# Re-partition of the kernel tail: finer pieces of the last down projection, and the final norm's scaling spread over GpSimd, ScalarE and VectorE

A Trainium2 kernel in raw Bass, reviewed for correctness before it was run.

## The reference

~~~python
import jax, jax.numpy as jnp
from jax import lax
import numpy as np
D_MODEL = 1024
BATCH = 1
SEQ = 256
DEPTH = 2
ATT_HEADS = 4
D_ATT = D_MODEL // 2
ATT_DV = D_ATT // ATT_HEADS
ATT_DK = ATT_DV // 2
CC_CH = D_MODEL // 4
CC_GROUPS = 4
CC_K = 31
SC_CH = D_MODEL // 4
SC_K = 3
D_MIX = D_ATT + CC_CH + SC_CH
Q_COLS = ATT_HEADS * 2 * ATT_DK
K_COLS = ATT_HEADS * 2 * ATT_DK
V_COLS = ATT_HEADS * ATT_DV
CC_COLS = 2 * CC_CH
SC_COLS = 3 * SC_CH
D_IN = Q_COLS + K_COLS + V_COLS + CC_COLS + SC_COLS
D_FF = ((8 * D_MODEL // 3 + 255) // 256) * 256
MEM_LEN = 256
XA_HEADS = 4
XA_HD = D_MODEL // XA_HEADS
Q_BLOCK = 128
EPS = 1e-6
kernel_name = "hymba_style_diffattn_conformer_shortconv_hybrid"
def rms_norm(x, g):
    xf = x.astype(jnp.float32)
    y = xf * lax.rsqrt(jnp.mean(xf * xf, axis=-1, keepdims=True) + EPS)
    return (y * g.astype(jnp.float32)).astype(x.dtype)
def layer_norm(x, g, b):
    xf = x.astype(jnp.float32)
    mu = jnp.mean(xf, axis=-1, keepdims=True)
    var = jnp.mean(jnp.square(xf - mu), axis=-1, keepdims=True)
    y = (xf - mu) * lax.rsqrt(var + EPS)
    return (y * g.astype(jnp.float32) + b.astype(jnp.float32)).astype(x.dtype)
def swiglu(h, w_gate, w_up, w_down):
    return (jax.nn.silu(h @ w_gate) * (h @ w_up)) @ w_down
def causal_depthwise_conv(u, w):
    k_w, c = w.shape
    return lax.conv_general_dilated(
        u, w[:, None, :].astype(u.dtype), window_strides=(1,), padding=[(k_w - 1, 0)],
        dimension_numbers=("NWC", "WIO", "NWC"), feature_group_count=c)
def diff_attention(q, k, v, lam, slopes):
    b, t = q.shape[0], q.shape[1]
    n_blocks = t // Q_BLOCK
    kpos = jnp.arange(t)
    scale = ATT_DK ** -0.5
    def block(i):
        start = i * Q_BLOCK
        qb = lax.dynamic_slice_in_dim(q, start, Q_BLOCK, axis=1)
        s = jnp.einsum("bqhcd,bkhcd->bhcqk", qb, k).astype(jnp.float32) * scale
        dist = (start + jnp.arange(Q_BLOCK))[:, None] - kpos[None, :]
        bias = -slopes[:, None, None] * dist.astype(jnp.float32)[None]
        s = jnp.where((dist >= 0)[None, None, None], s + bias[None, :, None], -jnp.inf)
        p = jax.nn.softmax(s, axis=-1)
        a = p[:, :, 0] - lam * p[:, :, 1]
        return jnp.einsum("bhqk,bkhd->bqhd", a.astype(v.dtype), v)
    out = lax.map(block, jnp.arange(n_blocks))
    return jnp.moveaxis(out, 0, 1).reshape(b, t, ATT_HEADS, ATT_DV)
def setup_inputs(seed: int = 0) -> dict:
    key = jax.random.key(seed)
    ks = iter(jax.random.split(key, 40))
    def nrm(shape, scale):
        return jax.random.normal(next(ks), shape, jnp.float32) * scale
    def gain(shape):
        return 1.0 + nrm(shape, 0.02)
    L, D, F = DEPTH, D_MODEL, D_FF
    return {
        "x": nrm((BATCH, SEQ, D), 1.0),
        "mem": nrm((BATCH, MEM_LEN, D), 1.0),
        "ffn1_norm": gain((L, D)),
        "ffn1_w_gate": nrm((L, D, F), D ** -0.5),
        "ffn1_w_up": nrm((L, D, F), D ** -0.5),
        "ffn1_w_down": nrm((L, F, D), F ** -0.5),
        "mix_norm": gain((L, D)),
        "w_in": nrm((L, D, D_IN), D ** -0.5),
        "lam_q1": nrm((L, ATT_DK), 0.1),
        "lam_k1": nrm((L, ATT_DK), 0.1),
        "lam_q2": nrm((L, ATT_DK), 0.1),
        "lam_k2": nrm((L, ATT_DK), 0.1),
        "diff_subln": gain((L, ATT_DV)),
        "cc_dw": nrm((L, CC_K, CC_CH), CC_K ** -0.5),
        "cc_dw_b": nrm((L, CC_CH), 0.01),
        "cc_ln_g": gain((L, CC_CH)),
        "cc_ln_b": nrm((L, CC_CH), 0.01),
        "sc_dw": nrm((L, SC_K, SC_CH), SC_K ** -0.5),
        "w_out": nrm((L, D_MIX, D), D_MIX ** -0.5),
        "xa_norm": gain((L, D)),
        "mem_norm": gain((L, D)),
        "xa_wq": nrm((L, D, XA_HEADS * XA_HD), D ** -0.5),
        "xa_wkv": nrm((L, D, 2 * XA_HEADS * XA_HD), D ** -0.5),
        "xa_wo": nrm((L, XA_HEADS * XA_HD, D), D ** -0.5),
        "ffn2_norm": gain((L, D)),
        "ffn2_w_gate": nrm((L, D, F), D ** -0.5),
        "ffn2_w_up": nrm((L, D, F), D ** -0.5),
        "ffn2_w_down": nrm((L, F, D), F ** -0.5),
        "final_norm": gain((D,)),
    }
def reference(x, mem, ffn1_norm, ffn1_w_gate, ffn1_w_up, ffn1_w_down, mix_norm, w_in,
              lam_q1, lam_k1, lam_q2, lam_k2, diff_subln, cc_dw, cc_dw_b, cc_ln_g, cc_ln_b,
              sc_dw, w_out, xa_norm, mem_norm, xa_wq, xa_wkv, xa_wo, ffn2_norm, ffn2_w_gate,
              ffn2_w_up, ffn2_w_down, final_norm):
    b, t, _ = x.shape
    slopes = 2.0 ** (-8.0 * jnp.arange(1, ATT_HEADS + 1, dtype=jnp.float32) / ATT_HEADS)
    for l in range(DEPTH):
        x = x + 0.5 * swiglu(rms_norm(x, ffn1_norm[l]), ffn1_w_gate[l], ffn1_w_up[l], ffn1_w_down[l])
        z = rms_norm(x, mix_norm[l]) @ w_in[l]
        zq, zk, zv, zc, zs = jnp.split(
            z, np.cumsum([Q_COLS, K_COLS, V_COLS, CC_COLS])[:].tolist(), axis=-1)
        lam_init = 0.8 - 0.6 * float(np.exp(-0.3 * l))
        lam = (jnp.exp(jnp.sum(lam_q1[l].astype(jnp.float32) * lam_k1[l].astype(jnp.float32)))
               - jnp.exp(jnp.sum(lam_q2[l].astype(jnp.float32) * lam_k2[l].astype(jnp.float32)))
               + lam_init)
        q = zq.reshape(b, t, ATT_HEADS, 2, ATT_DK)
        k = zk.reshape(b, t, ATT_HEADS, 2, ATT_DK)
        v = zv.reshape(b, t, ATT_HEADS, ATT_DV)
        o_att = diff_attention(q, k, v, lam, slopes)
        o_att = (rms_norm(o_att, diff_subln[l]) * (1.0 - lam_init)).reshape(b, t, D_ATT)
        ca, cg = jnp.split(zc, 2, axis=-1)
        u = ca * jax.nn.sigmoid(cg)
        u = causal_depthwise_conv(u, cc_dw[l]) + cc_dw_b[l]
        o_cc = jax.nn.silu(layer_norm(u, cc_ln_g[l], cc_ln_b[l]))
        gb, gc, hs = jnp.split(zs, 3, axis=-1)
        o_sc = gb * causal_depthwise_conv(gc * hs, sc_dw[l])
        x = x + jnp.concatenate([o_att, o_cc, o_sc], axis=-1) @ w_out[l]
        hq = (rms_norm(x, xa_norm[l]) @ xa_wq[l]).reshape(b, t, XA_HEADS, XA_HD)
        kv = rms_norm(mem, mem_norm[l]) @ xa_wkv[l]
        mk, mv = jnp.split(kv.reshape(b, MEM_LEN, 2, XA_HEADS, XA_HD), 2, axis=2)
        mk, mv = mk[:, :, 0], mv[:, :, 0]
        s = jnp.einsum("bqhd,bmhd->bhqm", hq, mk).astype(jnp.float32) * (XA_HD ** -0.5)
        p = jax.nn.softmax(s, axis=-1).astype(mv.dtype)
        o = jnp.einsum("bhqm,bmhd->bqhd", p, mv).reshape(b, t, XA_HEADS * XA_HD)
        x = x + o @ xa_wo[l]
        x = x + 0.5 * swiglu(rms_norm(x, ffn2_norm[l]), ffn2_w_gate[l], ffn2_w_up[l], ffn2_w_down[l])
    return rms_norm(x, final_norm)
_drawn_inputs = setup_inputs
def setup_inputs(seed=0):
    import zlib
    import numpy as np
    out = dict(_drawn_inputs(seed))
    spreads = {}
    factors = {'ffn1_norm': 3.739,
     'lam_q1': 3.103,
     'lam_k2': 2.801,
     'diff_subln': 4.854,
     'cc_dw_b': 7.347,
     'cc_ln_g': 6.607,
     'cc_ln_b': 8.0,
     'xa_norm': 8.0,
     'mem_norm': 8.0,
     'ffn2_norm': 6.05,
     'final_norm': 2.745}
    for name, (base, spread) in spreads.items():
        noise = np.random.default_rng([zlib.crc32(name.encode()), seed]).standard_normal(out[name].shape)
        drawn = base * np.exp(spread * noise) if base else spread * noise
        out[name] = __import__('jax').numpy.asarray(drawn.astype(out[name].dtype))
    for name, factor in factors.items():
        out[name] = (out[name] * factor).astype(out[name].dtype)
    return out
~~~

## The kernel before

This version passed the check below.

Parts that the change does not touch are left out, as marked.

~~~python
from contextlib import ExitStack
import concourse.bass as bass
from concourse import mybir
F32 = mybir.dt.float32
F32R = mybir.dt.float32r
BF16 = mybir.dt.bfloat16
ALU = mybir.AluOpType
ACT = mybir.ActivationFunctionType
AX_X = mybir.AxisListType.X
P = 128
EPS = 1e-6
NORMS = ("ffn1_norm", "mix_norm", "xa_norm", "ffn2_norm", "mem_norm")
D, T, L, F = 1024, 256, 2, 2816
HEADS, DK, DV = 4, 64, 128
CC, KC, KS = 256, 31, 3
XH, XD = 4, 256
KD = D // P
TT = T // P
N = 512
CF = P
STEPS = F // CF
LAST = STEPS - 1
BLOCK = 2048
RING = 3 * BLOCK
LOADS = 16
SLOTS_H = 4
OUT_ORDER = (3, 2, 0, 1)
AHEAD = 0
PIECES = ((0, 4),)
FFN_BLOCKS = 3 * STEPS
MIDDLE = 11 + 8 + 4 + 4 + 4
NB = 2 * FFN_BLOCKS + MIDDLE
NIN, NKV, NOUT, NQ, NO = 13, 8, 4, 6, 4
X_PARTS = ((0, 1), (1, 2), (2, 4), (4, 6), (6, 8))
# ... lines 35 to 63 left out
RING_BLOCKS = [((l,) + name, width) for l in range(L) for name, width in layer_blocks(l)]
INDEX = {name: i for i, (name, width) in enumerate(RING_BLOCKS)}
def ring_places():
    place, before, at = [], [], 0
    for i, (_, w) in enumerate(RING_BLOCKS):
        at = 0 if at + w > RING else at
        same = [j for j in range(i) if place[j] < at + w and at < place[j] + RING_BLOCKS[j][1]]
        place.append(at)
        before.append(max(same) + 1 if same else 0)
        at += w
    return place, before
PLACE, BEFORE = ring_places()
TRANSFERS = [2 if (name[1] == "q" and name[2] >= 4) or (name[1] == "in" and name[2] in (7, 8)) else 1 for name, _ in RING_BLOCKS]
def landed(i):
    return 16 * sum(TRANSFERS[j] for j in range(i % LOADS, i + 1, LOADS))
A_PAIR = (1, 0, 2, 3)
A_CC, A_SC, A_ATT = 0, 2, 4
C_GAIN = 0
C_SUB = C_GAIN + 8 * len(NORMS)
C_CCW = C_SUB + 1
C_CCB = C_CCW + 2 * KC
C_LNG = C_CCB + 2
C_LNB = C_LNG + 2
C_SCW = C_LNB + 2
C_LAM = C_SCW + 2 * KS
C_INIT = C_LAM + 4 * DK
C_REST = C_INIT + 1
NPAR = C_REST + 1
K_ID = 0
K_MEAN = K_ID + P
K_DIST = K_MEAN + P
NCONST = K_DIST + TT * T
MASKED = 1e30
# ... lines 97 to 106 left out
def hymba_kernel(nc, x_d, mem_d, memT_d, w_d, par_d, const_d, fin_d, out_d):
    ctx = ExitStack()
    with ctx:
        def sb(name, shape, dt=F32):
            return ctx.enter_context(nc.sbuf_tensor(name, shape, dt))
        def sem(name):
            return ctx.enter_context(nc.semaphore(name))
        def overlay(first, second):
            with nc.sbuf_tensor(*first) as early:
                pass
            return early, ctx.enter_context(nc.sbuf_tensor(*second))
        def signals(name, events):
            return Signals(sem(name), events)
        w_raw = sb("w_raw", [P, RING])
        w_hi = sb("w_hi", [P, RING], F32R)
        w_lo = sb("w_lo", [P, RING], F32R)
        x = sb("x", [P, TT, D])
        a = sb("a", [P, KD, 2, T], F32R)
        a_hi, a_lo = a[:, :, 0, :], a[:, :, 1, :]
        m_hi = sb("m_hi", [P, KD, T], F32R)
        m_lo = sb("m_lo", [P, KD, T], F32R)
        hT_hi = sb("hT_hi", [P, SLOTS_H, T], F32R)
        hT_lo = sb("hT_lo", [P, SLOTS_H, T], F32R)
        const = sb("const", [P, NCONST])
        ident = const[:, K_ID:K_ID + P]
        mean_w = const[:, K_MEAN:K_MEAN + P]
        par = sb("par", [P, NPAR])
        half = sb("half", [P, 8])
        ssf = sb("ssf", [P, 4])
        fbias = sb("fbias", [P, 2])
        froot = sb("froot", [P, 2])
        over_dv = sb("over_dv", [P, 8])
        eps = sb("eps", [P, 8])
        ssq = sb("ssq", [P, 2, TT])
        var = sb("var", [P, TT])
        rinv = sb("rinv", [P, TT])
        ssm = sb("ssm", [P, TT])
        rmem = sb("rmem", [P, TT])
        junk = sb("junk", [P, D], BF16)
        zqk, vx_lo = overlay(("zqk", [P, 2, TT, N], F32), ("vx_lo", [P, TT, D], F32R))
        qk_hi = sb("qk_hi", [P, 2 * HEADS, T], F32R)
        mean_r = sb("mean_r", [P, P], F32R)
        hq_hi, hq_lo = m_hi, m_lo
        p_hi, p_lo = hT_hi, hT_lo
        scratch = zqk[:, :, :, :].rearrange("p a t n -> p (a t n)")
        tail = scratch[:, 0:2 * T].rearrange("p (b t) -> p b t", b=2)
        gu = scratch[:, 2 * T:4 * T].rearrange("p (b t) -> p b t", b=2)
# ... lines 154 to 199 left out
        gsub = sb("gsub", [P, 1])
        fing = gbc[:, :, :].rearrange("p t n -> p (t n)")
        y = vx
        qk_lo = vx_hi[:, :, :].rearrange("p w (h t) -> p (w h) t", h=HEADS)
        GG = ctx.enter_context(nc.psum_tensor("G", [P, 4, N], F32))
        G = [GG[:, i, :] for i in range(4)]
        DD = ctx.enter_context(nc.psum_tensor("D", [P, 4, N], F32))
        DB = [DD[:, i, :] for i in range(4)]
# ... lines 208 to 248 left out
        s_end = sem("last_x_updated")
        s_sqr = sem("last_squares_ready")
        s_bias = sem("last_bias_ready")
        s_root = sem("last_root_ready")
        s_recip = sem("last_rinv_ready")
        s_gained = sem("x_times_final_gain")
        s_fin = [sem(f"final_ready{i}") for i in range(4)]
        s_mhi = sem("mem_hi_ready")
        s_mlo = sem("mem_lo_ready")
# ... lines 258 to 268 left out
        xa_act = signals("xa_act", "hq0 hq1 exp0 exp1 hq2 pT0 hq3 pT1 oT0 oT1 exp2 exp3 pT2 pT3 oT2 oT3".split())
        xa_dve = signals("xa_dve", "hq0 hq1 max0 p0 max1 p1 pT0 hq2 hq3 pT1 oT0 max2 oT1 p2 max3 p3 pT2 pT3 oT2 oT3".split())
        SCALE = DK ** -0.5
        XSCALE = XD ** -0.5
        GROUPS = ((0, 0, 4), (1, 0, 2), (1, 2, 2))
        SLOPES = [2.0 ** (-8.0 * (h + 1) / HEADS) for h in range(HEADS)]
        def part(i):
            return slice(PLACE[i], PLACE[i] + RING_BLOCKS[i][1])
        def heads(l, stage):
            return [i for i, ((bl, bs, n), _) in enumerate(RING_BLOCKS)
                    if (bl, bs) == (l, stage) and (n in (0, 1, 2, 3) if stage in ("in", "q") else n[0] == "gu" and n[1] < 2)]
        def after_ffn(l, f):
            return heads(l, "in") if f == 0 else heads(l + 1, "ffn1") if l + 1 < L else []
        def last_of(l, stage):
            n = {"ffn1": ("last",), "ffn2": ("last",), "out": NOUT - 1, "o": NO - 1}[stage]
            return INDEX[l, stage, n]
        LAST_STAGES = ("ffn1", "out", "o", "ffn2")
        FACTORS = (0.5, 1.0, 1.0, 0.5)
        ENDS = ((0, 0, N), (0, N, D), (1, 0, N), (1, N, D))
        def gu_end(l, f, c):
            ks = head_parts(4 * l + 3 * f)[-1] if c < 2 else late_parts(l, f, c)[-1]
            return INDEX[l, f"ffn{f + 1}", ("gu", c) + ks] + 1
        def chunk(l, f, c):
            return 2 * STEPS * l + STEPS * f + c + 1
        def gain(norm, k):
            c = C_GAIN + 8 * NORMS.index(norm) + k
            return par[:, c:c + 1]
        def col(c):
            return par[:, c:c + 1]
        def tok(t):
            return slice(t * P, (t + 1) * P)
        def xT(k, q):
            if q == 0:
                return DB[k % 4][:, k // 4 * T:(k // 4 + 1) * T]
            bank, c = (G[2], DB[0], DB[2])[k // 2 if k < 4 else 2], (k - 4) // 2 if k > 5 else 0
            if k % 2:
                bank = (G[3], DB[1], DB[3])[k // 2 if k < 4 else 2]
            return bank[:, c * T:(c + 1) * T]
        STORED = ((0, 0, N), (0, N, D), (1, 0, 3 * P), (1, 3 * P, D))
        def x_columns(p):
            return slice(P * X_PARTS[p][0], P * X_PARTS[p][1])
        def x_landed(p):
            return 32 if p == 0 else 16
        def load_first_x(engine, t):
            engine.dma_start(x[:, t, x_columns(0)], x_d[tok(t), x_columns(0)]).then_inc(s_x[0], 16)
        def load_x(engine, p):
            w = x_columns(p)
            engine.dma_start(x[:, :, w], x_d[:, w].rearrange("(t p) n -> p t n", p=P)).then_inc(s_x[p], 16)
        def kv_banks(ch):
            return DB[2:4] if ch % 2 == 0 else G[0:2]
        def pair(bank):
            return bank[:, :].rearrange("p (k t) -> p k t", k=2)
        HQ = (GG[:, 0:2, :], GG[:, 2:4, :], DD[:, 0:2, :], DD[:, 2:4, :])
        XA_S = G
        XA_PT = (G[2], G[3], G[0], G[1])
        XA_O = G
        S_BANKS = (DD[:, 0:2, :], GG[:, 0:2, :], GG[:, 2:4, :])
        Q_BANKS = (GG[:, 2:4, :], GG[:, 0:2, :])
        AT, PV = DB[0], DB[1]
        MEAN, VAR = G[2], G[3]
        block = ctx.enter_context(nc.Block())
        @block.sync
        def _(sp):
            def source(i):
                (l, stage, n), w = RING_BLOCKS[i]
                if stage == "in" and n in (7, 8):
                    at = l * NB + FFN_BLOCKS + 5
                    return w_d[at:at + 2].rearrange("a p (k c) -> a p k c", k=4)[:, :, :, (n - 7) * T:(n - 6) * T]
                if stage == "q" and n >= 4:
                    at = l * NB + FFN_BLOCKS + 23 + 2
                    return w_d[at:at + 2].rearrange("a p (k c) -> a p k c", k=4)[:, :, :, (n - 4) * T:(n - 3) * T]
# ... lines 340 to 376 left out
            for i, ((l, stage, n), _) in enumerate(RING_BLOCKS):
# ... lines 378 to 388 left out
                if (l, stage, n) == (0, "ffn1", ("down", 5)):
                    sp.dma_start(vx[:, :, :], mem_d.rearrange("(t p) n -> p t n", p=P)).then_inc(s_mem, 16)
                if (stage, n) == ("ffn2", ("down", 4)) and l + 1 < L:
                    load_par(l + 1)
            sp.dma_start(fing, fin_d).then_inc(s_fing, 16)
            for i in (0, 1, 3):
                t, lo, hi = STORED[i]
                sp.wait_ge(s_fin[i], 1)
                sp.dma_start(out_d[tok(t), lo:hi], y[:, t, lo:hi]).then_inc(s_out, 16)
            sp.wait_ge(s_out, 2 * 16 * TT)
        @block.gpsimd
        def _(pool):
            def rsqrt(out, mean_sq, v, n):
                nc.gpsimd.tensor_tensor(v, mean_sq, eps[:, 0:n], ALU.add)
                pool.drain()
                return nc.gpsimd.tensor_tensor(out, v, half[:, 0:n], ALU.pow)
            nc.gpsimd.memset(ident, 1.0)
            pool.drain()
            nc.gpsimd.affine_select(ident, ident, [[-1, P]], ALU.is_equal, 0.0, base=0, channel_multiplier=1
                                    ).then_inc(s_id, 1)
            nc.gpsimd.memset(half[:, :], -0.5)
            nc.gpsimd.memset(over_dv[:, :], 1.0 / DV)
            nc.gpsimd.memset(root[:, :], 0.5)
            nc.gpsimd.memset(per_root[:, :], SCALE)
            for h in range(HEADS):
                nc.gpsimd.memset(slopes[:, h:h + 1], -SLOPES[h] / SCALE)
            nc.gpsimd.memset(u_pad[:, :, :], 0.0)
            nc.gpsimd.memset(s_pad[:, :, :], 0.0)
            nc.gpsimd.memset(eps[:, :], EPS).then_inc(s_init, 1)
            pool.drain()
            def norm(l, phase):
                pool.wait_ge(s_ssq, l * 4 + phase + 1)
                if (l, phase) == (0, 0):
                    pool.wait_ge(s_first, 2)
                nc.gpsimd.tensor_tensor(var[:, :], ssq[:, 0, :], ssq[:, 1, :], ALU.add)
                pool.drain()
                rsqrt(rinv[:, :], var[:, :], var[:, :], TT).then_inc(s_rinv, 1)
            for l in range(L):
                norm(l, 0)
                pool.drain()
                if l == 0:
                    pool.wait_ge(s_ssm, 1)
                    rsqrt(rmem[:, :], ssm[:, :], var[:, :], TT).then_inc(s_rmem, 1)
                    pool.drain()
                norm(l, 1)
                pool.drain()
                nc.gpsimd.tensor_tensor(rms[:, :], var[:, :], root[:, :], ALU.pow)
                nc.gpsimd.tensor_tensor(qscale[:, :], rinv[:, :], per_root[:, :], ALU.mult)
                pool.drain()
                for t in range(TT):
                    last = nc.gpsimd.tensor_tensor(qslopes[:, t, :], slopes[:, :], rms[:, t:t + 1].to_broadcast([P, HEADS]),
                                                   ALU.mult)
                last.then_inc(att_pool.sem, att_pool.one("bias"))
                for t in range(TT):
                    squares = (att_act, att_dve)[t]
                    pool.wait_ge(squares.sem, squares.at(l, f"sso{t}"))
                    nc.gpsimd.tensor_tensor(varo[:, t, :], sso[:, t, :], over_dv[:, 0:HEADS], ALU.mult)
                    pool.drain()
                    rsqrt(ro[:, t, :], varo[:, t, :], varo[:, t, :], HEADS
                          ).then_inc(att_pool.sem, att_pool.one(f"ro{t}"))
                norm(l, 2)
                norm(l, 3)
        @block.scalar
        def _(act):
            A = nc.scalar.activation
            def split_block(i):
                if BEFORE[i]:
                    act.wait_ge(s_blk, BEFORE[i])
                act.wait_ge(w_in[i % LOADS], landed(i))
                A(w_hi[:, part(i)], w_raw[:, part(i)], ACT.Copy).then_inc(s_hi, 1)
            def split(l, stage, n):
                split_block(INDEX[l, stage, n] if stage[:3] == "ffn" else INDEX[l, stage, 0] + n)
            def a_hi_part(q, ks):
                for k in ks:
                    act.wait_ge(s_xT, 8 * q + k + 1)
                    if q == 0 and k >= 4:
                        act.wait_ge(s_alo, k - 3)
                    elif k >= 6:
                        act.wait_ge(s_alo, 8 * q + k - 1)
                    A(a_hi[:, k, :], xT(k, q), ACT.Copy, scale=gain(NORMS[q % 4], k)).then_inc(s_ahi, 1)
            def squares(q, n):
                for t in range(TT):
                    act.drain()
                    act.wait_ge(s_xup, 4 * (q - 1) + 2 * n + t + 1)
                    last = A(junk[:, 0:N], x[:, t, n * N:(n + 1) * N], ACT.Square, scale=D ** -0.5,
                             accum_out=ssq[:, n, t:t + 1])
                if n == 1:
# ... lines 476 to 481 left out
            def first_norm():
# ... lines 483 to 485 left out
                def second_tile_squares(n):
                    act.drain()
                    for p in ((0, 1, 2), (3, 4))[n]:
                        act.wait_ge(s_x[p], x_landed(p))
                    return A(junk[:, 0:N], x[:, 1, n * N:(n + 1) * N], ACT.Square, scale=D ** -0.5,
                             accum_out=ssq[:, n, 1:2])
                a_hi_part(0, range(1))
# ... lines 493 to 518 left out
            def copy_tail(l, f, c):
                act.wait_ge(s_blk, gu_end(l, f, c))
                A(tail[:, :, :], GG[:, 2 * (c % 2):2 * (c % 2) + 2, T:], ACT.Copy).then_inc(s_tail, 1)
            def silu(l, f, c):
                act.wait_ge(s_gu, chunk(l, f, c))
                A(sg[:, :], gu[:, 0, :], ACT.Silu).then_inc(s_silu, 1)
            def hidden_hi(l, f, c):
                act.wait_ge(s_h, chunk(l, f, c))
                A(hT_hi[:, c % SLOTS_H, :], hT[:, :], ACT.Copy).then_inc(s_hhi, 1)
            def broadcast(l, f):
                act.wait_ge(s_bc, 2 * l + f + 1)
                A(rinv_bc[:, :], DB[0][:, 0:T], ACT.Copy, scale=float(CC)).then_inc(s_rbc, 1)
            def memory_hi(l, k):
                act.wait_ge(s_mraw, 16 * l + 16)
                act.wait_ge(s_par, 16 * l + 16)
                A(m_hi[:, k, :], m_raw[:, k, :], ACT.Copy, scale=gain("mem_norm", k)).then_inc(s_mhi, 1)
            def memory_squares(t):
                act.drain()
# ... lines 537 to 575 left out
            def mixer(l):
# ... lines 577 to 592 left out
                if l == 0:
                    act.wait_ge(s_mbc, 1)
                    A(rmem_bc[:, :], DB[3][:, 0:T], ACT.Copy, scale=float(CC)).then_inc(s_mrbc, 1)
                split(l, "in", 7)
                act.wait_ge(s_blk, INDEX[l, "in", 0] + 6)
# ... lines 598 to 634 left out
                def exp(g):
                    t, _, n = GROUPS[g]
                    W = P * (t + 1)
# ... lines 638 to 682 left out
                act.wait_ge(conv_dve.sem, conv_dve.at(l, "acc"))
                A(a_hi[:, A_ATT:A_ATT + 2, :], acc[:, :, :], ACT.Copy).then_inc(conv_act.sem, conv_act.one("acchi"))
                act.wait_ge(att_pool.sem, att_pool.at(l, "ro0"))
                for h in range(HEADS):
# ... lines 687 to 689 left out
                act.wait_ge(conv_dve.sem, conv_dve.at(l, "sc"))
                A(a_hi[:, A_SC:A_SC + 2, :], accs[:, :, :], ACT.Copy).then_inc(conv_act.sem, conv_act.one("schi"))
                act.wait_ge(conv_dve.sem, conv_dve.at(l, "sq"))
                A(a_hi[:, A_ATT + 2:, :], sq[:, :, :], ACT.Copy).then_inc(conv_act.sem, conv_act.one("sqhi"))
                kv_hi(2)
                aT_copy(2)
# ... lines 696 to 703 left out
                act.drain()
                A(a_hi[:, A_CC:A_CC + 2, :], sq[:, :, :], ACT.Copy).then_inc(conv_act.sem, conv_act.one("cchi"))
                kv_hi(3)
                def o_hi(t):
                    act.wait_ge(att_pe.sem, att_pe.at(l, f"oT{t}"))
                    A(a_hi[:, A_ATT:, tok(t)], G[2 + t][:, :].rearrange("p (h t) -> p h t", h=HEADS), ACT.Copy,
                      scale=gsub[:, 0:1]).then_inc(att_act.sem, att_act.one(f"oT{t}"))
                split(l, "out", 2)
                o_hi(0)
# ... lines 713 to 718 left out
            def cross(l):
# ... lines 720 to 722 left out
                def hq_hi_part(h):
                    if h == 0:
                        act.wait_ge(xa_pe.sem, xa_pe.at(l, "q0"))
                    else:
                        act.wait_ge(s_blk, INDEX[l, "q", 0] + 3 + h)
                    A(hq_hi[:, 2 * h:2 * h + 2, :], HQ[h][:, :, 0:T], ACT.Copy).then_inc(xa_act.sem, xa_act.one(f"hq{h}"))
                def exp(h):
                    act.wait_ge(xa_dve.sem, xa_dve.at(l, f"max{h}"))
# ... lines 731 to 734 left out
                def pT_hi(h):
                    act.wait_ge(xa_pe.sem, xa_pe.at(l, f"pT{h}"))
                    A(p_hi[:, 2 * (h % 2):2 * (h % 2) + 2, :], pair(XA_PT[h]), ACT.Copy
                      ).then_inc(xa_act.sem, xa_act.one(f"pT{h}"))
                def oT_hi(h):
                    act.wait_ge(xa_pe.sem, xa_pe.at(l, f"pv{h}"))
                    A(a_hi[:, 2 * h:2 * h + 2, :], pair(XA_O[h]), ACT.Copy).then_inc(xa_act.sem, xa_act.one(f"oT{h}"))
                hq_hi_part(0)
                hq_hi_part(1)
# ... lines 744 to 759 left out
                oT_hi(2)
                oT_hi(3)
                for i in heads(l, "ffn2"):
                    split_block(i)
            load_first_x(act, 1)
            act.dma_start(par[:, 0:KD], par_d[0:1].rearrange("a p n -> (a p) n")[:, 0:KD]).then_inc(s_gain, 16)
            load_x(act, 1)
            load_x(act, 2)
            act.wait_ge(s_init, 1)
            A(junk[:, 0:8], eps[:, :], ACT.Silu)
            for l in range(L):
                act.wait_ge(s_gain, 16 * l + 16)
                ffn(l, 0)
                act.wait_ge(s_par, 16 * l + 16)
                mixer(l)
                cross(l)
                ffn(l, 1)
            A(junk[:, 0:8], eps[:, :], ACT.Sqrt)
            def scaled(i):
                t, lo, hi = STORED[i]
                act.wait_ge(s_recip, t + 1)
                act.wait_ge(s_gained, t + 1)
                A(y[:, t, lo:hi], y[:, t, lo:hi], ACT.Copy, scale=rinv[:, t:t + 1]).then_inc(s_fin[i], 1)
            for p, (t, lo, hi) in enumerate(ENDS):
                act.drain()
                act.wait_ge(s_end, p + 1)
                A(junk[:, lo:hi], x[:, t, lo:hi], ACT.Square, scale=D ** -0.5, accum_out=ssf[:, p:p + 1]
                  ).then_inc(s_sqr, 1)
                if p in (1, 3):
                    act.drain()
                    act.wait_ge(s_bias, t + 1)
                    A(froot[:, t:t + 1], ssf[:, p:p + 1], ACT.Sqrt, bias=fbias[:, t:t + 1]).then_inc(s_root, 1)
                if p == 2:
                    scaled(1)
            scaled(2)
            act.wait_ge(s_fin[2], 1)
            t, lo, hi = STORED[2]
            act.dma_start(out_d[tok(t), lo:hi], y[:, t, lo:hi]).then_inc(s_out, 16)
        @block.vector
        def _(dve):
            V = nc.vector
            def split_block(i):
                dve.wait_ge(s_hi, i)
                V.tensor_tensor(w_lo[:, part(i)], w_raw[:, part(i)], w_hi[:, part(i)].bitcast(F32), ALU.subtract
                                ).then_inc(s_lo, 1)
            def split(l, stage, n):
                split_block(INDEX[l, stage, n] if stage[:3] == "ffn" else INDEX[l, stage, 0] + n)
            def a_lo_part(q, ks):
                for k in ks:
                    dve.wait_ge(s_ahi, 8 * q + k + 1)
                    V.scalar_tensor_tensor(a_lo[:, k, :], xT(k, q), gain(NORMS[q % 4], k),
                                           a_hi[:, k, :].bitcast(F32), ALU.mult, ALU.subtract).then_inc(s_alo, 1)
            def x_update(n, factor):
                for t in range(TT):
                    xs = x[:, t, n * N:(n + 1) * N]
                    V.scalar_tensor_tensor(xs, DB[2 * n + t][:, :], factor, xs, ALU.mult, ALU.add
                                           ).then_inc(s_xup, 1)
            def first_half(q):
# ... lines 818 to 940 left out
            def mixer(l):
# ... lines 942 to 1035 left out
                def scores(g):
                    t, h0, n = GROUPS[g]
                    W = P * (t + 1)
# ... lines 1039 to 1054 left out
                def combine(g):
                    t, h0, n = GROUPS[g]
                    W = P * (t + 1)
# ... lines 1058 to 1148 left out
            def cross(l):
# ... lines 1150 to 1167 left out
                def normalise(h):
# ... lines 1169 to 1171 left out
                    for t in range(TT):
                        last = V.tensor_scalar(e_sb[:, h % 2, t, :], e_sb[:, h % 2, t, :], rden[:, t:t + 1], None, ALU.mult)
                    last.then_inc(xa_dve.sem, xa_dve.one(f"p{h}"))
                def pT_lo(h):
# ... lines 1176 to 1184 left out
                dve.wait_ge(s_rinv, 4 * l + 3)
                V.tensor_scalar(xs[:, :], rinv[:, :], XSCALE, None, ALU.mult)
                hq_lo_part(0)
                hq_lo_part(1)
# ... lines 1189 to 1216 left out
                split_block(heads(l, "ffn2")[3])
            lamj = v_sb[:, 0, 0:2 * DK].rearrange("p (a k) -> p a k", a=2)
            V.memset(acc[:, 0, 0:P], 0.0).then_inc(s_zero, 1)
            dve.wait_ge(s_init, 1)
            for l in range(L):
                ffn(l, 0)
                mixer(l)
                cross(l)
                ffn(l, 1)
            def update(p):
                t, lo, hi = ENDS[p]
                n = lo // N
                dve.wait_ge(s_piece, p + 1)
                V.scalar_tensor_tensor(x[:, t, lo:hi], DB[2 * n + t][:, lo - n * N:hi - n * N], 0.5, x[:, t, lo:hi],
                                       ALU.mult, ALU.add).then_inc(s_end, 1)
            def gained(t, n):
                w = slice(n * N, (n + 1) * N)
                return V.tensor_tensor(y[:, t, w], x[:, t, w], fing[:, w], ALU.mult)
            def scaled(i):
                t, lo, hi = STORED[i]
                V.tensor_scalar(y[:, t, lo:hi], y[:, t, lo:hi], rinv[:, t:t + 1], None, ALU.mult).then_inc(s_fin[i], 1)
            def inverse(t):
                dve.wait_ge(s_root, t + 1)
                V.reciprocal(rinv[:, t:t + 1], froot[:, t:t + 1]).then_inc(s_recip, 1)
                dve.drain()
            dve.wait_ge(s_fing, 16)
            update(0)
            dve.drain()
            gained(0, 0)
            dve.wait_ge(s_sqr, 1)
            V.tensor_scalar(fbias[:, 0:1], ssf[:, 0:1], EPS, None, ALU.add).then_inc(s_bias, 1)
            update(1)
            dve.drain()
            gained(0, 1).then_inc(s_gained, 1)
            update(2)
            inverse(0)
            scaled(0)
            update(3)
            dve.wait_ge(s_sqr, 3)
            V.tensor_scalar(fbias[:, 1:2], ssf[:, 2:3], EPS, None, ALU.add).then_inc(s_bias, 1)
            dve.drain()
            gained(1, 1)
            gained(1, 0).then_inc(s_gained, 1)
            inverse(1)
            scaled(3)
        @block.tensor
        def _(pe):
            M = nc.tensor.matmul
            TR = nc.tensor.transpose
            def weights(i):
                pe.wait_ge(s_lo, i + 1)
                return w_hi[:, part(i)], w_lo[:, part(i)]
            def product(out, hi, lo, whi, wlo, start, stop):
                M(out, hi, whi, start=start, stop=False)
                M(out, hi, wlo, start=False, stop=False)
                return M(out, lo, whi, start=False, stop=stop)
            def wide(l, stage, i, ahi, alo, banks, ks, cols=N, ready=None, between=None):
                whi, wlo = weights(INDEX[l, stage, i])
                for n, k in enumerate(ks):
                    if n == 2 and between is not None:
                        between()
                    if ready is not None:
                        pe.wait_ge(s_alo, ready + k + 1)
                    for t in range(TT):
                        last = product(banks[t][:, 0:cols], ahi[:, k, tok(t)], alo[:, k, tok(t)],
                                       whi[:, n * cols:(n + 1) * cols], wlo[:, n * cols:(n + 1) * cols],
                                       k == 0, k == KD - 1)
                last.then_inc(s_blk, 1)
            def tall(l, stage, i, hi, lo, banks, ks, ready=None, between=None):
                whi, wlo = weights(INDEX[l, stage, i])
                for n, k in enumerate(ks):
                    if n == len(ks) // 2 and between is not None:
                        between()
                    if ready is not None:
                        pe.wait_ge(s_alo, ready + k + 1)
                    for d in range(4):
                        out = banks[d // 2][:, d % 2 * T:(d % 2 + 1) * T]
                        w = slice(n * N + d * P, n * N + (d + 1) * P)
                        M(out, whi[:, w], hi[:, k, :], start=k == 0 and d % 2 == 0, stop=False)
                        M(out, whi[:, w], lo[:, k, :], start=False, stop=False)
                        last = M(out, wlo[:, w], hi[:, k, :], start=False, stop=k == KD - 1 and d % 2 == 1)
                last.then_inc(s_blk, 1)
            def first_down(l, stage, i, hi, lo, ks, between):
                whi, wlo = weights(INDEX[l, stage, i])
                for c in range(2):
                    for n, k in enumerate(ks):
                        w = slice(n * D + c * N, n * D + (c + 1) * N)
                        for t in range(TT):
                            last = product(DB[2 * c + t][:, :], hi[:, k, tok(t)], lo[:, k, tok(t)], whi[:, w], wlo[:, w],
                                           n == 0, False)
                    if c == 0:
                        between()
                last.then_inc(s_blk, 1)
            def down(l, stage, i, hi, lo, ks, start, between=None):
                whi, wlo = weights(INDEX[l, stage, i])
                for n, k in enumerate(ks):
                    if n == 1 and between is not None:
                        between()
                    for c in range(2):
                        w = slice(n * D + c * N, n * D + (c + 1) * N)
                        for t in range(TT):
                            last = product(DB[2 * c + t][:, :], hi[:, k, tok(t)], lo[:, k, tok(t)], whi[:, w],
                                           wlo[:, w], start and n == 0, False)
                last.then_inc(s_blk, 1)
            def last_down(q, hi, lo, ks):
                whi, wlo = weights(last_of(q // 4, LAST_STAGES[q % 4]))
                for c in range(2):
                    for n, k in enumerate(ks):
# ... lines 1325 to 1348 left out
            def first_blocks(l, q):
                for i in range(4):
                    if i == 1:
                        second_transposes(q)
                    wide(l, "in", i, a_hi, a_lo, G[0:2], range(2 * i, 2 * i + 2), ready=8 * q)
            def head_queries(whi, wlo, tiles, banks, ks, width, ready=None, between=None):
                for k in ks:
                    if ready is not None:
# ... lines 1357 to 1378 left out
            def queries(l, h, between):
                whi, wlo = weights(INDEX[l, "q", 2 + h])
                head_queries(whi, wlo, (0, 1), (DB[0:2], DB[2:4])[h - 2], range(KD), T, between=between).then_inc(s_blk, 1)
            def gate_up(l, f, c, ks, ready=None):
                for (bl, stage, n), _ in RING_BLOCKS:
                    if (bl, stage) == (l, f"ffn{f + 1}") and n[0:2] == ("gu", c) and n[2] <= ks[0] < n[3]:
# ... lines 1385 to 1423 left out
            def ffn(l, f):
# ... lines 1425 to 1446 left out
                def rinv_broadcast():
                    pe.wait_ge(s_diag, 2 * l + f + 1)
                    M(DB[0][:, 0:T], mean_r[:, :], diag_hi, start=True, stop=False)
                    M(DB[0][:, 0:T], mean_r[:, :], diag_lo, start=False, stop=True).then_inc(s_bc, 1)
                if q:
                    rinv_broadcast()
# ... lines 1453 to 1460 left out
                        gate_up(l, f, c, range(*ks))
                        if (q, c, ks) == (0, 2, (0, 2)):
                            rinv_broadcast()
                    if c < STEPS - 2:
                        down_chunk(c - 2)
                down_chunk(STEPS - 4)
                down_chunk(STEPS - 3)
                hidden_ready(LAST)
                ks = ((STEPS - 2) % SLOTS_H, LAST % SLOTS_H)
                if q < 4 * L - 1:
                    last_down(q, hT_hi, hT_lo, ks)
                    return
                whi, wlo = weights(last_of(l, stage))
                for t, at, end in ENDS:
                    c = at // N
                    for n, k in enumerate(ks):
                        w = slice(n * D + at, n * D + end)
                        last = product(DB[2 * c + t][:, at - c * N:end - c * N], hT_hi[:, k, tok(t)], hT_lo[:, k, tok(t)],
                                       whi[:, w], wlo[:, w], False, n == 1)
                    last.then_inc(s_piece, 1)
            def mixer(l):
                first_blocks(l, 4 * l + 1)
                wide(l, "in", 4, a_hi, a_lo, G[2:4], range(4))
                pe.wait_ge(conv_dve.sem, conv_dve.at(l, "u"))
                transpose_pairs(lambda t, i: u_sb[:, t, i * P:(i + 1) * P], [DB[0]], conv_pe, ["uT"])
                if l == 0:
                    pe.wait_ge(s_mdiag, 1)
                    for t in range(TT):
                        last = M(DB[3][:, tok(t)], mean_w, std[:, tok(t)], start=True, stop=True)
                    last.then_inc(s_mbc, 1)
                wide(l, "in", 5, a_hi, a_lo, G[2:4], range(4, 8))
                wide(l, "in", 6, a_hi, a_lo, G[0:2], range(8), cols=CC)
                pe.wait_ge(conv_act.sem, conv_act.at(l, "gbc"))
                def self_queries(ch):
                    whi, wlo = weights(INDEX[l, "in", 7 + ch])
                    head_queries(whi, wlo, (0, 1), (G[2:4], G[0:2])[ch], range(KD), T).then_inc(s_blk, 1)
                self_queries(0)
                pe.wait_ge(conv_dve.sem, conv_dve.at(l, "gch"))
# ... lines 1499 to 1510 left out
                PRODUCTS = ((qk_hi, qk_hi), (qk_hi, qk_lo), (qk_lo, qk_hi))
                def S(g):
                    t, h0, n = GROUPS[g]
                    W = P * (t + 1)
# ... lines 1515 to 1550 left out
                BETWEEN = {5: lambda: moment("mean", A_ATT, MEAN), 6: lambda: moment("var", A_ATT + 2, VAR)}
# ... lines 1552 to 1574 left out
                kv(7)
                def out(i, between=None):
                    k = 2 * A_PAIR[i]
                    down(l, "out", i, a_hi, a_lo, (k, k + 1), False, between=between)
# ... lines 1579 to 1597 left out
            def cross(l):
# ... lines 1599 to 1618 left out
                def pv(h):
# ... lines 1620 to 1628 left out
                    last.then_inc(xa_pe.sem, xa_pe.one(f"pv{h}"))
                def o(h, between=None):
                    pe.wait_ge(xa_dve.sem, xa_dve.at(l, f"oT{h}"))
                    down(l, "o", h, a_hi, a_lo, (2 * h, 2 * h + 1), h == 0, between=between)
# ... lines 1633 to 1656 left out
def kernel(**inputs):
# ... lines 1658 to 1737 left out
    args = [nc.dram_tensor(k, v.shape, F32, kind="ExternalInput").ap() for k, v in arrays.items()]
    out = nc.dram_tensor("out_dram", (T, D), F32, kind="ExternalOutput").ap()
# ... lines 1740 to 1743 left out
~~~

## The change

The change shortens the end of the kernel. The last 512-column piece of token tile 1 is split into two 256-column pieces, so that the residual update and the sum of squares of the first half overlap the remaining matmuls. The first tile's final scaling moves to the idle GpSimd engine. ScalarE scales one half of the second tile, and VectorE produces the other half in one fused `scalar_tensor_tensor`. The bias for the last square root now folds in two partial sums of squares.

~~~diff
--- before.py
+++ after.py
@@ -131,9 +131,9 @@
         ident = const[:, K_ID:K_ID + P]
         mean_w = const[:, K_MEAN:K_MEAN + P]
         par = sb("par", [P, NPAR])
         half = sb("half", [P, 8])
-        ssf = sb("ssf", [P, 4])
+        ssf = sb("ssf", [P, 5])
         fbias = sb("fbias", [P, 2])
         froot = sb("froot", [P, 2])
         over_dv = sb("over_dv", [P, 8])
         eps = sb("eps", [P, 8])
@@ -283,9 +283,9 @@
             n = {"ffn1": ("last",), "ffn2": ("last",), "out": NOUT - 1, "o": NO - 1}[stage]
             return INDEX[l, stage, n]
         LAST_STAGES = ("ffn1", "out", "o", "ffn2")
         FACTORS = (0.5, 1.0, 1.0, 0.5)
-        ENDS = ((0, 0, N), (0, N, D), (1, 0, N), (1, N, D))
+        ENDS = ((0, 0, N), (0, N, D), (1, 0, N), (1, N, N + T), (1, N + T, D))
         def gu_end(l, f, c):
             ks = head_parts(4 * l + 3 * f)[-1] if c < 2 else late_parts(l, f, c)[-1]
             return INDEX[l, f"ffn{f + 1}", ("gu", c) + ks] + 1
         def chunk(l, f, c):
@@ -303,9 +303,9 @@
             bank, c = (G[2], DB[0], DB[2])[k // 2 if k < 4 else 2], (k - 4) // 2 if k > 5 else 0
             if k % 2:
                 bank = (G[3], DB[1], DB[3])[k // 2 if k < 4 else 2]
             return bank[:, c * T:(c + 1) * T]
-        STORED = ((0, 0, N), (0, N, D), (1, 0, 3 * P), (1, 3 * P, D))
+        STORED = ((0, 0, N), (0, N, D), (1, 0, N), (1, N, D))
         def x_columns(p):
             return slice(P * X_PARTS[p][0], P * X_PARTS[p][1])
         def x_landed(p):
             return 32 if p == 0 else 16
@@ -447,8 +447,14 @@
                     rsqrt(ro[:, t, :], varo[:, t, :], varo[:, t, :], HEADS
                           ).then_inc(att_pool.sem, att_pool.one(f"ro{t}"))
                 norm(l, 2)
                 norm(l, 3)
+            pool.wait_ge(s_recip, 1)
+            pool.wait_ge(s_gained, 1)
+            for i in range(2):
+                t, lo, hi = STORED[i]
+                nc.gpsimd.tensor_scalar(y[:, t, lo:hi], y[:, t, lo:hi], rinv[:, t:t + 1], None, ALU.mult
+                                        ).then_inc(s_fin[i], 1)
         @block.scalar
         def _(act):
             A = nc.scalar.activation
             def split_block(i):
@@ -774,27 +780,22 @@
                 mixer(l)
                 cross(l)
                 ffn(l, 1)
             A(junk[:, 0:8], eps[:, :], ACT.Sqrt)
-            def scaled(i):
-                t, lo, hi = STORED[i]
-                act.wait_ge(s_recip, t + 1)
-                act.wait_ge(s_gained, t + 1)
-                A(y[:, t, lo:hi], y[:, t, lo:hi], ACT.Copy, scale=rinv[:, t:t + 1]).then_inc(s_fin[i], 1)
             for p, (t, lo, hi) in enumerate(ENDS):
                 act.drain()
                 act.wait_ge(s_end, p + 1)
                 A(junk[:, lo:hi], x[:, t, lo:hi], ACT.Square, scale=D ** -0.5, accum_out=ssf[:, p:p + 1]
                   ).then_inc(s_sqr, 1)
-                if p in (1, 3):
+                if p in (1, 4):
                     act.drain()
                     act.wait_ge(s_bias, t + 1)
                     A(froot[:, t:t + 1], ssf[:, p:p + 1], ACT.Sqrt, bias=fbias[:, t:t + 1]).then_inc(s_root, 1)
-                if p == 2:
-                    scaled(1)
-            scaled(2)
+            t, lo, hi = STORED[2]
+            act.wait_ge(s_recip, t + 1)
+            act.wait_ge(s_gained, t + 1)
+            A(y[:, t, lo:hi], y[:, t, lo:hi], ACT.Copy, scale=rinv[:, t:t + 1]).then_inc(s_fin[2], 1)
             act.wait_ge(s_fin[2], 1)
-            t, lo, hi = STORED[2]
             act.dma_start(out_d[tok(t), lo:hi], y[:, t, lo:hi]).then_inc(s_out, 16)
         @block.vector
         def _(dve):
             V = nc.vector
@@ -1231,11 +1232,8 @@
                                        ALU.mult, ALU.add).then_inc(s_end, 1)
             def gained(t, n):
                 w = slice(n * N, (n + 1) * N)
                 return V.tensor_tensor(y[:, t, w], x[:, t, w], fing[:, w], ALU.mult)
-            def scaled(i):
-                t, lo, hi = STORED[i]
-                V.tensor_scalar(y[:, t, lo:hi], y[:, t, lo:hi], rinv[:, t:t + 1], None, ALU.mult).then_inc(s_fin[i], 1)
             def inverse(t):
                 dve.wait_ge(s_root, t + 1)
                 V.reciprocal(rinv[:, t:t + 1], froot[:, t:t + 1]).then_inc(s_recip, 1)
                 dve.drain()
@@ -1249,17 +1247,17 @@
             dve.drain()
             gained(0, 1).then_inc(s_gained, 1)
             update(2)
             inverse(0)
-            scaled(0)
             update(3)
-            dve.wait_ge(s_sqr, 3)
-            V.tensor_scalar(fbias[:, 1:2], ssf[:, 2:3], EPS, None, ALU.add).then_inc(s_bias, 1)
-            dve.drain()
-            gained(1, 1)
+            update(4)
             gained(1, 0).then_inc(s_gained, 1)
+            dve.wait_ge(s_sqr, 4)
+            V.scalar_tensor_tensor(fbias[:, 1:2], ssf[:, 2:3], EPS, ssf[:, 3:4], ALU.add, ALU.add).then_inc(s_bias, 1)
             inverse(1)
-            scaled(3)
+            t, lo, hi = STORED[3]
+            V.scalar_tensor_tensor(y[:, t, lo:hi], x[:, t, lo:hi], rinv[:, t:t + 1], fing[:, lo:hi], ALU.mult, ALU.mult
+                                   ).then_inc(s_fin[3], 1)
         @block.tensor
         def _(pe):
             M = nc.tensor.matmul
             TR = nc.tensor.transpose
@@ -1475,9 +1473,9 @@
                     c = at // N
                     for n, k in enumerate(ks):
                         w = slice(n * D + at, n * D + end)
                         last = product(DB[2 * c + t][:, at - c * N:end - c * N], hT_hi[:, k, tok(t)], hT_lo[:, k, tok(t)],
-                                       whi[:, w], wlo[:, w], False, n == 1)
+                                       whi[:, w], wlo[:, w], False, n == 1 and end % N == 0)
                     last.then_inc(s_piece, 1)
             def mixer(l):
                 first_blocks(l, 4 * l + 1)
                 wide(l, "in", 4, a_hi, a_lo, G[2:4], range(4))
~~~

## The check

The check is the build for the chip, then a run in the instruction-level simulator with its race detector on. The run must end, and the outputs must be finite and agree with the reference within bounds. The ways it can end:

A. it passes
B. a data race: two accesses to the same memory (SBUF, PSUM or DRAM) that nothing orders, a PSUM bank conflict among them
C. a semaphore race: a wait that different increments can meet, or an increment or clear that is not ordered with a wait and can change what the wait sees
D. deadlock or hang: instructions wait on each other for ever, whether the build finds the cycle, the simulator stops, or the run times out
E. NaN or inf turns up in an output or on the way
F. wrong values: finite, but they differ from the reference by more than the check allows
G. a read of memory that was never written or still holds another tile's data, or an access out of bounds
H. the build refuses the kernel: no space, an operand or instruction that the hardware rules do not allow, or a check of the builder such as low-precision accumulation
I. the chip stops the program with an error

## The review, before the run

**PSUM bank `DB[3]` (least trusted).** `ENDS` used to hold four pieces, each filling one bank: `DB[0]`, `DB[2]`, `DB[1]`, `DB[3]`. VectorE could read a finished bank while TensorE wrote a different one. Now `(1, N, N + T), (1, N + T, D)` both give `c = at // N = 1` and `t = 1`, so both land in `DB[3]`, at columns 0:256 and 256:512.

TensorE raises `s_piece` to 4 on the last matmul of piece 3. It then goes straight into piece 4, six matmuls into `DB[3][:, 256:512]`, with no wait in that loop. VectorE's `update(3)` does `dve.wait_ge(s_piece, p + 1)`, that is 4, and reads `DB[3][:, 0:256]`. Nothing orders that read against the piece 4 writes.

The bytes are disjoint, but the bank and all four quadrants are shared. The Trainium skill's PSUM page says a TensorE write and a VectorE access in one bank × quadrant collide even at disjoint columns. It says ordering must be by bank, not by address.

The kernel follows that rule elsewhere. `a_hi_part` waits on `s_alo` at `k - 3` for q = 0, and at `8 * q + k - 1` for k >= 6. Those waits only keep ScalarE and VectorE reads of two halves of one bank apart.

The overlap is also real in time. At full PE rate, piece 4 takes about 6 × 256 / 2.4 GHz ≈ 0.64 µs. `update(3)` follows `update(2)` and `inverse(0)`, which should finish around the end of piece 3. The purpose of the split is this overlap.

**Accumulation flags.** `n == 1 and end % N == 0` gives stop False for end = 768 and True for 512 and 1024. `DB[3]` therefore stays one group, and `update(3)` reads it while the group is open. The values in columns 0:256 are complete by then, so arithmetic is right.

**Semaphore counts.** `s_piece` gets 5 increments and is waited to 5. `s_end` gets 5 and ScalarE waits 1..5. `s_sqr` is waited at 1 and 4. `s_bias`, `s_root`, `s_recip` and `s_gained` each reach 2. Each `s_fin[i]` has one producer. `s_out` reaches 64 from four stores.

**Deadlock.** VectorE issues `update(3)`, `update(4)` and `gained(1, 0)` before `dve.wait_ge(s_sqr, 4)`. ScalarE's fourth square needs only `s_end` 4. Its second root needs `s_bias` 2, which VectorE issues before waiting on `s_root` 2. No cycle.

**GpSimd scaling.** `s_gained` >= 1 comes from `gained(0, 1)`. The drain after `update(1)` puts `gained(0, 0)` before it, so both halves of y tile 0 are ready. `s_recip` >= 1 covers `rinv[:, 0:1]`. VectorE later writes only `rinv[:, 1:2]`, a different column.

**VectorE hazards.** `gained(1, 0)` reads x columns from `update(2)`, drained inside `inverse(0)`. The final fused op reads `update(3)`, `update(4)` and `rinv[:, 1:2]`, all drained inside `inverse(1)`.

**ScalarE.** The drain at each loop head orders the `junk` writes. `ssf` has 5 columns, matching p = 0..4. Its scaling of `STORED[2]` waits for `s_recip` and `s_gained` at 2, then stores after `s_fin[2]`.

**Numerics.** `fbias[:, 1:2]` is ssf2 + EPS + ssf3, and the root adds ssf4: the whole row. `(x * rinv) * fing` matches the reference. The four `STORED` pieces cover the output exactly.

**Legality.** `nc.gpsimd.tensor_scalar` with a `[P, 1]` fp32 scalar is new to the visible code, where GpSimd uses `tensor_tensor` against constant tiles. All operands are in SBUF and fp32. A refusal is possible, but nothing shown forbids it.

The GpSimd, ScalarE and VectorE hand-offs close. The unordered write and read in `DB[3]` does not.

Chances: A 19%, B 67%, C 1%, D 2%, E 1%, F 2%, G 2%, H 5%, I 1%.

Forecast: B

## The result

The version failed with a data race.

~~~text
PsumBankConflict: PSUM bank conflict (core 0): DVE READ(D) and the earlier PE WRITE(D) both use PSUM bank 7, partitions 0-31, and nothing orders them: the earlier instruction is PE instruction #6289 and engine DVE is only synchronized with PE instructions through #6283. Two engines may not access one 2048-byte PSUM bank within the same 32-partition quadrant at the same time, reads included and whether or not their bytes overlap (here partitions 0-127 on PE and 0-127 on DVE): the bank is one single-ported RAM per partition and the hardware does not arbitrate. On trn2 the NEFF runs to completion and NRT reports TRAINIUM_NC_ERROR_TYPE_PSUM_COLLISION (NRT_EXEC_COMPLETED_WITH_ERR, code 1004), a colliding read can return corrupted data and a colliding Activation or DVE write is mostly dropped; measured for every pairing of a PE write, an Activation read or write and a DVE read or write in one block, clean across quadrants and across banks. Order the two with a semaphore wait, or put them on different banks. (neuron-cc's scheduler fences such pairs, in a pass concourse does not run; Tile serializes the accesses to each PSUM bank.)
Prior Instruction I-11629 :  PE Matmult out=[dt.float32@D_set+1792:[[2048, 128], [1, 256]]] in=[dt.float32r@w_hi_set+5888:[[6144, 128], [1, 256]], dt.float32r@hT_lo_set+384:[[1024, 128], [1, 128]]] start_tensor_calc=False stop_tensor_calc=True tile_size=(128, 128) tile_position=(0, 0)  update:S[last_piece_summed]++1
Current Instruction I-4687 : DVE TensorScalarPtr wait:S[last_piece_summed]>=4 out=[dt.float32@x_set+1536:[[2048, 128], [1, 256]]] in=[dt.float32@D_set+1536:[[2048, 128], [1, 256]], 0.5, dt.float32@x_set+1536:[[2048, 128], [1, 256]]] op0=AluOpType.mult reverse0=False op1=AluOpType.add reverse1=False apply_transpose=False is_tensor_scalar_addr=False is_scalar_tensor_tensor=True is_tensor_tensor_scan=False negate_second_output=False  update:S[last_x_updated]++1
~~~

## The repair

A later version passed the same check. Against the failing version:

~~~diff
--- before.py
+++ after.py
@@ -1222,20 +1222,24 @@
             for l in range(L):
                 ffn(l, 0)
                 mixer(l)
                 cross(l)
                 ffn(l, 1)
             def update(p):
                 t, lo, hi = ENDS[p]
                 n = lo // N
                 dve.wait_ge(s_piece, p + 1)
-                V.scalar_tensor_tensor(x[:, t, lo:hi], DB[2 * n + t][:, lo - n * N:hi - n * N], 0.5, x[:, t, lo:hi],
-                                       ALU.mult, ALU.add).then_inc(s_end, 1)
+                if p == 3:
+                    hi = D
+                sums = G[0][:, 0:T] if p == 4 else DB[2 * n + t][:, lo - n * N:hi - n * N]
+                if p == 4:
+                    dve.drain()
+                V.scalar_tensor_tensor(x[:, t, lo:hi], sums, 0.5, x[:, t, lo:hi], ALU.mult, ALU.add).then_inc(s_end, 1)
             def gained(t, n):
                 w = slice(n * N, (n + 1) * N)
                 return V.tensor_tensor(y[:, t, w], x[:, t, w], fing[:, w], ALU.mult)
             def inverse(t):
                 dve.wait_ge(s_root, t + 1)
                 V.reciprocal(rinv[:, t:t + 1], froot[:, t:t + 1]).then_inc(s_recip, 1)
                 dve.drain()
             dve.wait_ge(s_fing, 16)
             update(0)
@@ -1467,20 +1471,22 @@
                 ks = ((STEPS - 2) % SLOTS_H, LAST % SLOTS_H)
                 if q < 4 * L - 1:
                     last_down(q, hT_hi, hT_lo, ks)
                     return
                 whi, wlo = weights(last_of(l, stage))
                 for t, at, end in ENDS:
                     c = at // N
                     for n, k in enumerate(ks):
                         w = slice(n * D + at, n * D + end)
-                        last = product(DB[2 * c + t][:, at - c * N:end - c * N], hT_hi[:, k, tok(t)], hT_lo[:, k, tok(t)],
-                                       whi[:, w], wlo[:, w], False, n == 1 and end % N == 0)
+                        own = (t, end - at) == (1, T) and end == D
+                        to = G[0][:, 0:T] if own else DB[2 * c + t][:, at - c * N:end - c * N]
+                        last = product(to, hT_hi[:, k, tok(t)], hT_lo[:, k, tok(t)],
+                                       whi[:, w], wlo[:, w], own and n == 0, n == 1)
                     last.then_inc(s_piece, 1)
             def mixer(l):
                 first_blocks(l, 4 * l + 1)
                 wide(l, "in", 4, a_hi, a_lo, G[2:4], range(4))
                 pe.wait_ge(conv_dve.sem, conv_dve.at(l, "u"))
                 transpose_pairs(lambda t, i: u_sb[:, t, i * P:(i + 1) * P], [DB[0]], conv_pe, ["uT"])
                 if l == 0:
                     pe.wait_ge(s_mdiag, 1)
                     for t in range(TT):
~~~

## Which parts matter

Each of these was run through the same check:

- only the part of the repair at lines 1231 to 1232 (from `V.scalar_tensor_tensor(x[:, t, lo:hi], DB[2 * n + t][:, lo - n * N:hi `) of the failing version: failed with a data race, as before
- only the part of the repair at lines 1476 to 1477 (from `last = product(DB[2 * c + t][:, at - c * N:end - c * N], hT_hi[:, k, t`) of the failing version: gave wrong values ("output 0 (1, 256, 1024): relative error 5.993e-02 (under 2e-2 is asked for); farthest at (0, 139, 990): -1.805001139640808 for 0.27332404255867004")

## Why

**The fault.** The lines are the new `ENDS`, whose fourth and fifth pieces are `(1, N, N + T), (1, N + T, D)`, together with the bank that TensorE chooses, `DB[2 * c + t]`. With `c = at // N`, both pieces give c = 1 and t = 1. Both therefore land in `DB[3]`, in columns 0:256 and 256:512. The old `ENDS` gave each piece a bank of its own, so VectorE read one bank while TensorE filled another.

**How the message comes about.**
- TensorE runs six matmuls per piece, two values of k times the three `M` calls in `product`. The last one carries `last.then_inc(s_piece, 1)`.
- `update(3)` waits for `s_piece` at 4, which the end of piece 3 provides. It then reads `DB[3][:, 0:256]`, printed as `D_set+1536` with 256 columns.
- TensorE goes on into piece 4 without a wait and writes `D_set+1792`, which is `DB[3][:, 256:512]`.

The numbers agree. The PE instruction in the message writes columns from 1792 and increments the piece semaphore, so it is the last of piece 4's six: #6284 to #6289. VectorE is synchronized "only … through #6283", the end of piece 3. `G` and `D` hold four banks each, so `DB[3]` as bank 7 fits too. The bytes are disjoint, but the bank and the quadrants are shared.

**What the repair does.** On TensorE, piece 4 now goes to `G[0][:, 0:T]`. The start flag `own and n == 0` makes it a fresh group, since G[0] holds older data. TensorE no longer writes `DB[3]` after piece 3, so nothing is left to collide with `update(3)`. This cures the fault and does not merely silence the check: the two engines use different banks and may still overlap.

The move splits the sum for columns 768:1024. The earlier hidden chunks remain in `DB[3]`, and the last two (20 and 21) are in `G[0]`. The VectorE lines follow from that. `hi = D` for p == 3 makes `update(3)` add the whole of `DB[3]`, and `update(4)` adds `G[0]`. Now `update(4)` reads x columns that `update(3)` has just written, which explains the added `dve.drain()`.

**The runs of the parts decide the roles.**
- The VectorE part alone still fails with a data race: TensorE still writes piece 4 into `DB[3]`.
- The TensorE part alone no longer reports a race but gives wrong values, farthest at (0, 139, 990). That is token tile 1, a column of piece 4, where `update(4)` still reads a `DB[3]` that lacks the last two chunks.

The TensorE part removes the race, and the VectorE part keeps the sum right. Both are needed.

The return of the stop flag to `n == 1` only closes `DB[3]`'s group at piece 3, now its last. It does not order anything.

The GpSimd, ScalarE and fused VectorE scaling are untouched by the repair, and the later version passed with them. They had no part in the fault.

**Not settled.** No run shows whether the drain is needed by itself, or whether the check would have objected to reading `DB[3]` with its group left open. The message shows missing ordering, not how far the two accesses overlap in time. A wait on `s_end` at 4 before piece 4 on TensorE should also order the pair, at the cost of the overlap of `update(3)` with those matmuls (not run).

## On a chip

Yes, if the two accesses meet in time, which no run shows. The Trainium skill's PSUM page reports that a TensorE write and a VectorE read in one bank × quadrant collide even on disjoint columns: the run ends with status 1004 and the read can return wrong data. Here that data would enter x for the second token tile and, through the sum of squares, the scale of its rows.

## The review in hindsight

The review named the fault and chose the right letter. The deciding step was working out the bank for both new pieces: "Now `(1, N, N + T), (1, N + T, D)` both give `c = at // N = 1` and `t = 1`, so both land in `DB[3]`". It then noticed that the wait for 4 reaches no further than piece 3. Its count of six unordered matmuls matches the distance from #6283 to #6289 in the message.

It also found evidence inside the kernel: the `s_alo` waits in `a_hi_part` hold apart reads of two halves of one bank. That showed the rule was already being obeyed by bank and not by byte.

One claim went beyond the evidence. "The overlap is also real in time" rests on an estimate that no run shows. The forecast did not need it, because the detector objects to missing order alone. The statement that arithmetic is right with the group left open was likewise never tested, since the race came first.

## What to carry to other kernels

When a PSUM result is cut into finer pieces so that one engine can read while TensorE writes on, compute the bank of each piece before and after the cut. Disjoint columns of one bank in the same quadrants still need a semaphore between the engines, or a second bank. If the later piece moves to another bank part-way through its sum, check that it has its own start flag there, that no open group or unordered access is left in that bank, and that the reader adds both partial sums; moving only the writer gave wrong values here.
